# Ordering of the Vector engine's progress increments on `z_proc` when the second half's gate-input chunks begin

A Trainium2 kernel in raw Bass, reviewed for correctness before it was run.

## The reference

~~~python
import jax, jax.numpy as jnp
from jax import lax
import numpy as np
D_MODEL = 1024
BATCH = 1
SEQ = 1024
DEPTH = 2
N_HEADS_A = 8
HEAD_DIM = 64
WIDTH_A = N_HEADS_A * HEAD_DIM
N_IDX_HEADS = 8
IDX_DIM = 32
TOPK_MAX = 256
Q_BLOCK = 128
IDX_SCALE = (N_IDX_HEADS ** -0.5) * (IDX_DIM ** -0.5)
N_GROUPS_B = 8
GROUP_DIM_B = 64
WIDTH_B = N_GROUPS_B * GROUP_DIM_B
CHUNK = 128
IN_SPLITS = (WIDTH_A, HEAD_DIM, HEAD_DIM, N_IDX_HEADS * IDX_DIM, IDX_DIM, N_IDX_HEADS, WIDTH_B, WIDTH_B)
IN_WIDTH = WIDTH_A + 2 * HEAD_DIM + N_IDX_HEADS * IDX_DIM + IDX_DIM + N_IDX_HEADS + 2 * WIDTH_B
CONV_WIDTH = 31
D_FF = 4 * D_MODEL
ROPE_THETA = 10000.0
EPS = 1e-6
N_EVEN = (DEPTH + 1) // 2
N_ODD = DEPTH // 2
kernel_name = "hybrid_dsa_gmlp_conformer_block"
def rms_norm(x, g):
    xf = x.astype(jnp.float32)
    y = xf * lax.rsqrt(jnp.mean(xf * xf, axis=-1, keepdims=True) + EPS)
    return (y * g.astype(jnp.float32)).astype(x.dtype)
def rope(x, positions):
    d = x.shape[-1]
    half = d // 2
    inv_freq = ROPE_THETA ** (-jnp.arange(half, dtype=jnp.float32) * 2.0 / d)
    ang = positions.astype(jnp.float32)[..., None] * inv_freq
    cos = jnp.cos(ang)[:, :, None, :]
    sin = jnp.sin(ang)[:, :, None, :]
    xf = x.astype(jnp.float32)
    x1, x2 = xf[..., :half], xf[..., half:]
    out = jnp.concatenate([x1 * cos - x2 * sin, x2 * cos + x1 * sin], axis=-1)
    return out.astype(x.dtype)
def split_columns(z, sizes):
    outs, start = [], 0
    for s in sizes:
        outs.append(z[..., start:start + s])
        start += s
    return outs
def dsa_attention(q, k, v, qi, ki, wi):
    B, S = q.shape[0], q.shape[1]
    topk = min(TOPK_MAX, S // 4)
    nb = S // Q_BLOCK
    key_pos = jnp.arange(S)
    ki32 = ki.astype(jnp.float32)
    def to_blocks(a):
        return a.reshape((B, nb, Q_BLOCK) + a.shape[2:]).swapaxes(0, 1)
    def block_fn(args):
        blk, qb, qib, wib = args
        t = blk * Q_BLOCK + jnp.arange(Q_BLOCK)
        causal = key_pos[None, :] <= t[:, None]
        logits = jnp.einsum('bqhe,bse->bqhs', qib.astype(jnp.float32), ki32)
        score = jnp.einsum('bqh,bqhs->bqs', wib.astype(jnp.float32), jax.nn.relu(logits))
        score = jnp.where(causal[None], score, -jnp.inf)
        _, idx = lax.top_k(score, topk)
        k_sel = jax.vmap(lambda kk, ii: kk[ii])(k, idx)
        v_sel = jax.vmap(lambda vv, ii: vv[ii])(v, idx)
        valid = idx <= t[None, :, None]
        att = jnp.einsum('bqhd,bqkd->bqhk', qb.astype(jnp.float32),
                         k_sel.astype(jnp.float32)) * (HEAD_DIM ** -0.5)
        att = jnp.where(valid[:, :, None, :], att, -jnp.inf)
        p = jax.nn.softmax(att, axis=-1)
        out = jnp.einsum('bqhk,bqkd->bqhd', p, v_sel.astype(jnp.float32))
        return out.astype(qb.dtype)
    out = lax.map(block_fn, (jnp.arange(nb), to_blocks(q), to_blocks(qi), to_blocks(wi)))
    return out.swapaxes(0, 1).reshape(B, S, -1)
def spatial_gating(uv, g_v, w_s, b_s):
    B, S = uv.shape[0], uv.shape[1]
    u, vv = uv[..., :WIDTH_B], uv[..., WIDTH_B:]
    vv = rms_norm(vv, g_v)
    vv = vv.reshape(B, S // CHUNK, CHUNK, N_GROUPS_B, GROUP_DIM_B)
    w = w_s * jnp.tril(jnp.ones((CHUNK, CHUNK), dtype=w_s.dtype))[None]
    sv = jnp.einsum('gij,bcjgd->bcigd', w, vv) + b_s.T[None, None, :, :, None]
    return u * sv.reshape(B, S, WIDTH_B)
def even_layer(x, positions, g_norm, w_in, g_q, g_k, g_kidx, g_vb, w_s, b_s, w_out):
    B, S, _ = x.shape
    h = rms_norm(x, g_norm)
    z = h @ w_in
    q, k, v, qi, ki, wi, u, vb = split_columns(z, IN_SPLITS)
    q = rope(rms_norm(q.reshape(B, S, N_HEADS_A, HEAD_DIM), g_q), positions)
    k = rope(rms_norm(k, g_k)[:, :, None, :], positions)[:, :, 0]
    qi = rope(qi.reshape(B, S, N_IDX_HEADS, IDX_DIM), positions)
    ki = rope(rms_norm(ki, g_kidx)[:, :, None, :], positions)[:, :, 0]
    wi = wi * IDX_SCALE
    a_out = dsa_attention(q, k, v, qi, ki, wi)
    b_out = spatial_gating(jax.nn.gelu(jnp.concatenate([u, vb], axis=-1)), g_vb, w_s, b_s)
    return x + jnp.concatenate([a_out, b_out], axis=-1) @ w_out
def odd_layer(x, g_norm, w_pw1, w_dw, b_dw, g_conv, w_pw2):
    h = rms_norm(x, g_norm)
    z = h @ w_pw1
    y = z[..., :D_MODEL] * jax.nn.sigmoid(z[..., D_MODEL:])
    y = lax.conv_general_dilated(
        y, w_dw[:, None, :].astype(y.dtype), window_strides=(1,),
        padding=[(CONV_WIDTH - 1, 0)], dimension_numbers=('NWC', 'WIO', 'NWC'),
        feature_group_count=D_MODEL) + b_dw
    y = jax.nn.silu(rms_norm(y, g_conv))
    return x + y @ w_pw2
def channel_mixer(x, g_norm, w1, w2):
    h = rms_norm(x, g_norm)
    return x + jnp.square(jax.nn.relu(h @ w1)) @ w2
def setup_inputs(seed: int = 0) -> dict:
    key = jax.random.key(seed)
    ks = jax.random.split(key, 24)
    f32 = jnp.float32
    nrm = lambda k, shape, scale: jax.random.normal(k, shape, f32) * scale
    gain = lambda k, shape: 1.0 + 0.05 * jax.random.normal(k, shape, f32)
    x = jax.random.normal(ks[0], (BATCH, SEQ, D_MODEL), f32)
    offs = jax.random.randint(ks[1], (BATCH, 1), 0, 1024, dtype=jnp.int32)
    positions = (offs + jnp.arange(SEQ, dtype=jnp.int32)[None, :]).astype(jnp.int32)
    return {
        "x": x,
        "positions": positions,
        "ev_g_norm": gain(ks[2], (N_EVEN, D_MODEL)),
        "ev_w_in": nrm(ks[3], (N_EVEN, D_MODEL, IN_WIDTH), D_MODEL ** -0.5),
        "ev_g_q": gain(ks[4], (N_EVEN, HEAD_DIM)),
        "ev_g_k": gain(ks[5], (N_EVEN, HEAD_DIM)),
        "ev_g_kidx": gain(ks[6], (N_EVEN, IDX_DIM)),
        "ev_g_vb": gain(ks[7], (N_EVEN, WIDTH_B)),
        "ev_w_s": nrm(ks[8], (N_EVEN, N_GROUPS_B, CHUNK, CHUNK), 0.5 * CHUNK ** -0.5),
        "ev_b_s": 1.0 + nrm(ks[9], (N_EVEN, N_GROUPS_B, CHUNK), 0.05),
        "ev_w_out": nrm(ks[10], (N_EVEN, WIDTH_A + WIDTH_B, D_MODEL), (WIDTH_A + WIDTH_B) ** -0.5),
        "od_g_norm": gain(ks[11], (N_ODD, D_MODEL)),
        "od_w_pw1": nrm(ks[12], (N_ODD, D_MODEL, 2 * D_MODEL), D_MODEL ** -0.5),
        "od_w_dw": nrm(ks[13], (N_ODD, CONV_WIDTH, D_MODEL), CONV_WIDTH ** -0.5),
        "od_b_dw": nrm(ks[14], (N_ODD, D_MODEL), 0.01),
        "od_g_conv": gain(ks[15], (N_ODD, D_MODEL)),
        "od_w_pw2": nrm(ks[16], (N_ODD, D_MODEL, D_MODEL), D_MODEL ** -0.5),
        "ff_g_norm": gain(ks[17], (DEPTH, D_MODEL)),
        "ff_w1": nrm(ks[18], (DEPTH, D_MODEL, D_FF), D_MODEL ** -0.5),
        "ff_w2": nrm(ks[19], (DEPTH, D_FF, D_MODEL), 0.5 * D_FF ** -0.5),
    }
def reference(x, positions, ev_g_norm, ev_w_in, ev_g_q, ev_g_k, ev_g_kidx, ev_g_vb,
              ev_w_s, ev_b_s, ev_w_out, od_g_norm, od_w_pw1, od_w_dw, od_b_dw,
              od_g_conv, od_w_pw2, ff_g_norm, ff_w1, ff_w2):
    for layer in range(DEPTH):
        i = layer // 2
        if layer % 2 == 0:
            x = even_layer(x, positions, ev_g_norm[i], ev_w_in[i], ev_g_q[i], ev_g_k[i],
                           ev_g_kidx[i], ev_g_vb[i], ev_w_s[i], ev_b_s[i], ev_w_out[i])
        else:
            x = odd_layer(x, od_g_norm[i], od_w_pw1[i], od_w_dw[i], od_b_dw[i],
                          od_g_conv[i], od_w_pw2[i])
        x = channel_mixer(x, ff_g_norm[layer], ff_w1[layer], ff_w2[layer])
    return x
_drawn_inputs = setup_inputs
def setup_inputs(seed=0):
    import zlib
    import numpy as np
    out = dict(_drawn_inputs(seed))
    spreads = {}
    factors = {'ev_g_q': 8.0,
     'ev_g_k': 8.0,
     'ev_g_kidx': 5.064,
     'ev_g_vb': 7.143,
     'od_b_dw': 6.855,
     'ev_b_s': 4.107,
     'od_g_norm': 3.249,
     'od_g_conv': 3.043}
    for name, (base, spread) in spreads.items():
        noise = np.random.default_rng([zlib.crc32(name.encode()), seed]).standard_normal(out[name].shape)
        drawn = base * np.exp(spread * noise) if base else spread * noise
        out[name] = __import__('jax').numpy.asarray(drawn.astype(out[name].dtype))
    for name, factor in factors.items():
        out[name] = (out[name] * factor).astype(out[name].dtype)
    return out
~~~

## The kernel before

This version failed with a semaphore race:

~~~text
SemaphoreRace: Activation (I-15227) waits for semaphore $135 z_proc >= 20, which can be met by DVE (I-20041) (incremented it to 20) and also by DVE (I-20043) (incremented it to 21): on hardware the wait may pass after either.
~~~

Parts that the change does not touch are left out, as marked.

~~~python
from contextlib import ExitStack
import numpy as np
import concourse.bass as bass
from concourse import mybir
ALU = mybir.AluOpType
ACT = mybir.ActivationFunctionType
F32 = mybir.dt.float32
F32R = mybir.dt.float32r
I32 = mybir.dt.int32
AX_X = mybir.AxisListType.X
P = 128
SEQ = 1024
D = 1024
KT = D // P
HALF = 512
HT = HALF // P
HEADS, HD = 8, 64
IH, ID = 8, 32
TOPK = 256
ROUNDS = TOPK // 8
GROUPS, GD = 8, 64
IDX_SCALE = (IH ** -0.5) * (ID ** -0.5)
CONV = 31
EPS = 1e-6
K0, V0, QI0, WI0 = 0, 96, 160, 416
KH = HD // 2 + ID // 2
C0 = 424
CHUNK_COLS = [C0, 512, 512, 512]
KV, QC, UC, VC = range(4)
ORDER = ((KV, QC, UC, VC), (KV, UC, VC, QC))
NSTEP = 32
NEG = -1e30
TAKEN = -3e38
G_EV, G_FF0, G_OD, G_CONV, G_FF1, B_DW = range(6)
ZB = 16
WOUT, FF0, PW1, PW2, FF1 = ZB, ZB + 8, ZB + 72, ZB + 88, ZB + 96
EARLY = (2, 3, 6, 7)
NBLOCK = ZB + 160
STAGES = [("wout", 0, WOUT, 8), ("ff0", 0, FF0, 64), ("wout", 1, WOUT, 8), ("pw1", 0, PW1, 16),
          ("ff0", 1, FF0, 64), ("pw1", 1, PW1, 16),
          ("pw2", 0, PW2, 8), ("ff1", 0, FF1, 64), ("pw2", 1, PW2, 8), ("ff1", 1, FF1, 64)]
FIRST = {}
# ... lines 43 to 46 left out
NUNIT = _n
AHEAD = 3
NORM_AT, Q_AT = (3, 2), 6
CAT_AT = ((2, 5), (1, 4))
LAST_CAT_AT = 7
# ... lines 52 to 57 left out
IN_FLIGHT = (4, 2)
KEYS_TURN = {(5, 3): 0, (6, 1): 1, (6, 7): 2, (7, 6): 3, (19, 1): 4, (20, 1): 5, (21, 1): 6, (22, 1): 7}
QI_TURN = {(5, 5): 2, (7, 0): 3, (20, 4): 4, (24, 0): 5}
LOGIT_PLAN = {7: 8, 8: 6, 9: 2, **{at: 3 for at in range(21, 31)}, 31: 2}
LATE = 6
QI_LATE = {25: 6, 27: 7}
TOPK_PLAN = {9: 2, 10: 2, 11: 2, 24: 1, 25: 1}
TOPK_BESIDE = (12, 13, 14, 15, 20, 21, 22, 23)
LEFT_OUT = P // 8
assert sum(TOPK_PLAN.values()) + len(TOPK_BESIDE) == LEFT_OUT
TOPK_ALONE = (26, 26, 27, 27, 28, 29, 30, 31)
TOPK_BEHIND = [4 * LEFT_OUT + 2 * n for n in range(len(TOPK_ALONE), ROUNDS - LEFT_OUT)]
TOPK_HEADS = [n % 3 == 0 and n // 3 < len(TOPK_BEHIND) for n in range(64)]
STEPS_01 = 2 * (LEFT_OUT + ROUNDS)
X_SQUARES = {4: (0, 1), 5: (2, 3, 4), 6: (5, 6, 7)}
SPATIAL_AT = {13: 0, 14: 1, 15: 2, 18: 3, 25: 4, 26: 5, 27: 6, 28: 7}
Q_FIRST = (28, 6)
SLOTS_AT = {(s, k): 3 * (s - 29) + n for s in range(29, 32) for n, k in enumerate((-1, 3, 6)) if 3 * (s - 29) + n < HEADS}
QI_ROTATE = {3: 2, 5: 3, 18: 4, 20: 5, 27: 6, 28: 7}
Q_ROTATE = {7: 0, 11: 1, 29: 2, 31: 3}
LOGIT_TILES = [(t, h, c0, min(c0 + HALF, P * (t + 1))) for t in range(2, 8) for h in range(IH)
# ... lines 79 to 127 left out
TR = transposition_groups()
CATS = [n for key, n in TR.items() if key[0] == "cat"]
LOGITS = [0, 0, 0]
for _t in range(2, 8):
    LOGITS.append(LOGITS[-1] + IH * ((_t + 4) // 4))
UPS = {("ff0", 0): 0, ("ff0", 1): 32, ("ff1", 0): 64, ("ff1", 1): 96}
CONV_IN = {("ff0", 1): "conv0", ("ff1", 0): "conv1"}
CONSTS = 3
CONSTS_IN = 16 * 5
CREDIT = 2
CONV_BANK = 4
CONV_ORDER = [(k, ct) for group in ((0, 1, 2), (3, 4, 5), (6, 7)) for k in range(CONV) for ct in group]
CONV_UNITS = 48
# ... lines 141 to 151 left out
def build(nc, x_t, positions, inv_freq, weights, gains, g_head, g_vb, w_s, b_s, w_dw, out_t):
    with ExitStack() as ctx:
# ... lines 154 to 157 left out
        KB = 1024
# ... lines 159 to 253 left out
        psum = nc.alloc_psum_tensor("psum", [P, 8, HALF], F32)
# ... lines 255 to 269 left out
        def sem(name):
            return ctx.enter_context(nc.semaphore(name))
# ... lines 272 to 296 left out
        z_read = sem("z_read")
        z_proc = sem("z_proc")
        z_sq = sem("z_sq")
        r_up = sem("r_up")
# ... lines 301 to 340 left out
        PREPS = ["z0", "z1", "ff0_0", "pw1_0", "ff0_1", "pw1_1", "ff1_0", "ff1_1"]
        PREP = {name: n for n, name in enumerate(PREPS)}
        STATS = ["z0", "z1", "ff0_0", "pw1_0", "ff0_1", "pw1_1", "conv0", "ff1_0", "conv1", "ff1_1"]
        STAT = {name: n for n, name in enumerate(STATS)}
        BCS = [s for s in STATS if s[0] != "z"]
        BC = {name: n for n, name in enumerate(BCS)}
        OPERAND = {("ff0", 0): (h_buf, hid_buf), ("pw1", 0): (h_buf, None), ("ff0", 1): (hid_buf, h_buf),
# ... lines 348 to 462 left out
        def _(pe):
# ... lines 464 to 511 left out
            def turn_keys(t):
                pe.wait_ge(z_proc, 16 * (t // 4) + t % 4 + 1)
                k_stack, ki_stack = stacks_of(t)
                transpose_group(("k", t, 0), lambda bank: [
# ... lines 516 to 535 left out
            def spatial(t):
                pe.wait_ge(z_proc, step_of(VC, t) + 1)
                if t == 0:
                    pe.wait_ge(ws_up, 1)
# ... lines 540 to 713 left out
        def _(pool):
# ... lines 715 to 741 left out
            T = nc.gpsimd.tensor_tensor
# ... lines 743 to 765 left out
            def queries(s, t):
                pool.wait_ge(z_read, s + 1)
                pool.wait_ge(z_sq, t + 1)
                link(T(q_tok[:, t], q_tok[:, t], gh[:, None, 0:HD].broadcast_to([P, HEADS, HD]), ALU.mult))
                pool.wait_ge(z_proc, s + 1)
                link(nc.gpsimd.tensor_scalar(r_q[:, t, :], r_q[:, t, :], 1.0 / HD, EPS, ALU.mult, ALU.add))
                link(T(r_q[:, t, :], r_q[:, t, :], minus_half[:], ALU.pow))
# ... lines 773 to 893 left out
        def _(act):
# ... lines 895 to 929 left out
            def evacuate(s):
# ... lines 931 to 936 left out
                if c == KV:
                    if t >= 2:
                        act.wait_ge(z_proc, s - 1)
                    if t >= 5:
                        act.wait_ge(qi_done, t - 4)
# ... lines 942 to 950 left out
                elif c == QC:
                    act.wait_ge(z_proc, s if j else s - 3)
                    if t == 4:
                        act.wait_ge(spat_up, 8)
# ... lines 955 to 959 left out
                else:
                    if t:
                        act.wait_ge(spat_up, t)
                    act.wait_ge(z_proc, s)
                    link(nc.scalar.activation(qz[:], src, ACT.Gelu_apprx_tanh, scale=r))
                    nc.scalar.activation(src, qz[:], ACT.Square, accum_out=vsum[:, t % 2:t % 2 + 1]
# ... lines 966 to 984 left out
            def relu(n):
                t, h, c0, c1 = LOGIT_TILES[n]
                if n in (LOGITS[2], LOGITS[4]):
                    act.wait_ge(z_proc, t // 4 * 16 + 4)
                act.wait_ge(logit_up, n + 1)
                if n >= 2:
# ... lines 991 to 1207 left out
        def _(dve):
            V = nc.vector
# ... lines 1210 to 1273 left out
            for k in range(KT):
                prep_low(k, k, x_slot[0][k], h_buf, G_EV)
            for k in range(KT):
                add_x_squares(0, k)
            dve.wait_ge(rope_in, 32)
            link(V.tensor_copy(pos_f, pos_i[:]))
            ang = qz[:, 0:8 * KH].rearrange("p (t f) -> p t f", t=8)
            turns = tmp[:].rearrange("p a n -> p (a n)")[:, 0:16 * KH].rearrange("p (a t f) -> p a t f", a=2, t=8)
            link(V.tensor_tensor(ang, inv_f[:, None, :].broadcast_to([P, 8, KH]),
                                 pos_f[:, :, None].broadcast_to([P, 8, KH]), ALU.mult))
            TWO_PI = 2 * np.pi
            C1 = 6.28125
            C2 = float(np.float32(np.round((TWO_PI - C1) * 2 ** 19) / 2 ** 19))
            C3 = float(np.float32(TWO_PI - C1 - C2))
            MAGIC = 1.5 * 2 ** 23
            tables = rope_tables[:]
            V.tensor_scalar(turns[:, 0], ang, float(1 / TWO_PI), 0.0, ALU.mult, ALU.add)
            link(V.tensor_scalar(turns[:, 1], ang, float(1 / TWO_PI), 0.25, ALU.mult, ALU.add))
            rms_x(0)
            link(V.tensor_scalar(turns, turns, MAGIC, None, ALU.add))
            link(V.tensor_scalar(turns, turns, MAGIC, None, ALU.subtract))
            for a in range(2):
                ins = V.scalar_tensor_tensor(out=rope_tables[:, a], in0=turns[:, a], scalar=-C1, in1=ang,
                                             op0=ALU.mult, op1=ALU.add)
            link(ins)
            link(V.scalar_tensor_tensor(out=tables, in0=turns, scalar=-C2, in1=tables, op0=ALU.mult, op1=ALU.add))
            link(V.scalar_tensor_tensor(out=tables, in0=turns, scalar=-C3, in1=tables, op0=ALU.mult, op1=ALU.add))
            link(V.tensor_scalar(cos, cos, float(np.pi / 2), None, ALU.add))
            V.tensor_scalar(tables, tables, 3.1415925, -3.1415925, ALU.min, ALU.max).then_inc(rope_arg, 1)
            dve.wait_ge(consts_in, CONSTS_IN)
            dve.wait_ge(consts_up, CONSTS)
            dve.wait_ge(limit_up, 1)
            def process_keys(s, t, n):
                dve.wait_ge(z_read, s + 1)
                z = zt[:, t % 3]
                V.tensor_scalar(w_idx[t % 4], z[:, WI0:WI0 + IH], -IDX_SCALE if t == 2 else IDX_SCALE, None, ALU.mult)
                x, g = (a.rearrange("p (a d) -> p a d", a=2) for a in (z[:, K0:V0], gh[:, HD:HD + 2 * KH]))
                dve.wait_ge(r_up, n + 1)
                for m, at in enumerate((slice(0, HD // 2), slice(HD // 2, KH))):
                    ins = V.scalar_tensor_tensor(out=x[:, :, at], in0=x[:, :, at], scalar=r_k[:, t % 2, m:m + 1],
                                                 in1=g[:, :, at], op0=ALU.mult, op1=ALU.mult)
                link(ins)
                y, other = (tmp[:, m, 0:2 * KH].rearrange("p (a d) -> p a d", a=2) for m in range(2))
                c, s = cos[:, t, :], sin[:, t, :]
                V.tensor_tensor(y, x, c[:, None, :].broadcast_to([P, 2, KH]), ALU.mult)
                V.tensor_tensor(other[:, 0], x[:, 1], s, ALU.mult)
                link(V.tensor_tensor(other[:, 1], x[:, 0], s, ALU.mult))
                V.tensor_tensor(y[:, 0], y[:, 0], other[:, 0], ALU.subtract)
                link(V.tensor_tensor(y[:, 1], y[:, 1], other[:, 1], ALU.add))
                if t >= 2:
                    dve.wait_ge(tr_up, TR["k", t - 2, 0] + 1)
                k_stack, ki_stack = stacks_of(t)
                stacks = [(k_stack[:].rearrange("p n (a d) -> p n a d", a=2), y[:, :, 0:HD // 2], 4),
                          (ki_stack[:].rearrange("p n (a d) -> p n a d", a=2), y[:, :, HD // 2:KH], 3)]
                for stack, src, _ in stacks:
                    ins = V.tensor_copy(stack[:, 0:2], src[:, None].broadcast_to([P, 2, 2, src.shape[2]]))
                link(ins)
                for stack, src, end in stacks:
                    d = src.shape[2]
                    ins = V.tensor_tensor(stack[:, 2:end], src[:, None].broadcast_to([P, end - 2, 2, d]),
                                          stack[:, 0:end - 2].bitcast(F32), ALU.subtract)
                ins.then_inc(z_proc, 1)
            def process_queries(s, t, beside):
                dve.wait_ge(z_sq, t + 1)
                V.tensor_reduce(r_q[:, t, :], qz[:].rearrange("p (n d) -> p n d", n=HEADS), AX_X, ALU.add
                                ).then_inc(z_proc, 1)
                for job in beside:
                    job()
            def process_v(s, t, n, beside):
                for job in beside:
                    job()
                dve.wait_ge(r_up, n + 1)
                V.scalar_tensor_tensor(out=qz[:], in0=qz[:], scalar=r_v[:, t % 2:t % 2 + 1], in1=gvb[:],
                                       op0=ALU.mult, op1=ALU.mult).then_inc(z_proc, 1)
            def gate_v(t):
                dve.wait_ge(spat_up, t + 1)
                groups = psum[:, 7, :].rearrange("p (g d) -> p g d", g=GROUPS)
                link(V.tensor_tensor(groups, groups, bs[:][:, :, None].broadcast_to([P, GROUPS, GD]), ALU.add))
                V.tensor_tensor(b_tok[:, t, :], b_tok[:, t, :], psum[:, 7, :], ALU.mult).then_inc(spat_used, 1)
            def index_scores(n):
                t, h, c0, c1 = LOGIT_TILES[n]
                dve.wait_ge(logit_relu, n + 1)
                scores = score[t][:, ::-1] if t == 2 else score[t][:]
                sums = psum[:, 6:8, :].rearrange("p b n -> p (b n)") if t >= LATE else scores
                dst, src, w = (scores if h == IH - 1 else sums)[:, c0:c1], relu_of(n)[:, 0:c1 - c0], w_idx[t % 4][:, h:h + 1]
                if h == 0:
                    ins = V.tensor_scalar(dst, src, w, None, ALU.mult)
                else:
                    dve.wait_ge(logit_used, n if t < 4 else n - 1)
                    ins = V.scalar_tensor_tensor(out=dst, in0=src, scalar=w, in1=sums[:, c0:c1], op0=ALU.mult, op1=ALU.add)
                ins.then_inc(logit_used, 1)
                if n + 1 == LOGITS[t + 1]:
                    dve.wait_ge(logit_used, n + 1)
                    last = scores[:, P * t:P * (t + 1)]
                    link(V.tensor_tensor(last, last, tri[:], ALU.add))
            def topk_maxima(z, tiles, done):
                if not isinstance(done, int) or done:
                    wait_apart(dve, topk_step, done - (len(tiles) - 1) + z, passed_v)
                V.max(top8[z], score[tiles[z]][:]).then_inc(topk_step, 1)
            def topk_take(z, tiles, done):
                s = score[tiles[z]][:]
                wait_apart(dve, topk_step, done + 1 + z, passed_v)
                if tiles[z] == 2:
                    n = done // 4 * 8
                    link(V.tensor_tensor(top8[z], top8[z], limit[:, n:n + 8], ALU.min))
                V.match_replace(out=s, in_to_replace=top8[z], in_values=s, imm_value=TAKEN).then_inc(topk_step, 1)
            def topk(tiles, done):
                for step in (topk_maxima, topk_take):
                    for z in range(len(tiles)):
                        step(z, tiles, done)
            def topk_in_parts(tiles, done):
                return [lambda step=step, z=z: step(z, tiles, done)
                        for step in (topk_maxima, topk_take) for z in range(len(tiles))]
            def split_queries(t):
                dve.wait_ge(q_done, t + 1)
                if t % 4:
                    dve.wait_ge(tr_up, TR["q", t - 1, 1] + 1)
                stack = stack_of(t)
                link(V.tensor_scalar(stack[:, :, 0, :], q_tok[:, t], -(HD ** -0.5), None, ALU.mult))
                V.scalar_tensor_tensor(out=stack[:, :, 1, :], in0=q_tok[:, t], scalar=-(HD ** -0.5),
                                       in1=stack[:, :, 0, :].bitcast(F32), op0=ALU.mult, op1=ALU.subtract
                                       ).then_inc(q_split, 1)
            def cat(t, g):
                j, n = t % 4, TR["cat", t, g]
                dve.wait_ge(cat_hi, 2 * t + g + 1)
                cols = slice(j * P, (j + 1) * P)
                V.tensor_tensor(hid_buf[:, 1, branch_rows(g), cols],
                                psum[:, 4 + n % 3, :].rearrange("p (k n) -> p k n", k=4),
                                hid_buf[:, 0, branch_rows(g), cols].bitcast(F32), ALU.subtract
                                ).then_inc(cat_lo, 1)
            def normalise(t):
                dve.wait_ge(exp_up, 8 * t + 8)
                link(V.reciprocal(r_inv, row_sum[t % 2]))
                dve.wait_ge(pv_up, 8 * t + 8)
                V.tensor_tensor(a_tok_of(t)[:].rearrange("p (n d) -> p n d", n=HEADS),
                                psum[:, 7, :].rearrange("p (n d) -> p n d", n=HEADS),
                                r_inv[:, :, None].broadcast_to([P, HEADS, HD]), ALU.mult).then_inc(att_norm, 1)
            def mask(t):
                if t >= 2:
                    dve.wait_ge(topk_step, {2: 4 * LEFT_OUT, 3: STEPS_01, 4: STEPS_01 + 4 * ROUNDS
                                            }.get(t, STEPS_01 + 8 * ROUNDS))
                    if t == 2:
                        link(V.tensor_scalar(mask2[:], score[t][:, ::-1], 0.1 * NEG, -NEG, ALU.is_lt, ALU.mult))
                    else:
                        link(V.tensor_scalar(score[t][:], score[t][:], 0.9 * TAKEN, -NEG, ALU.is_gt, ALU.mult))
            def attention_slot(a, half=0):
                t, h = a // 8, a % 8
                n = P * (t + 1)
                dve.wait_ge(qk_up, a + 1)
                if a >= IN_FLIGHT[half]:
                    dve.wait_ge(exp_up, a - IN_FLIGHT[half] + 1)
                logits, m = logits_of(a, n), bias_of(a)
                if t >= 2:
                    V.tensor_tensor_reduce(out=slot(s_buf, a, n), in0=logits,
                                           in1=(mask2 if t == 2 else score[t])[:], scale=1.0,
                                           scalar=-NEG, op0=ALU.add, op1=ALU.min, accum_out=m
                                           ).then_inc(qk_masked, 1)
                else:
                    V.tensor_reduce(m, logits, AX_X, ALU.min).then_inc(qk_masked, 1)
                if h == NORM_AT[half] and t % 4:
                    if t % 4 >= 2:
                        dve.wait_ge(cat_hi, 2 * (t - 1))
                    normalise(t - 1)
                for c in cats_at(half, a):
                    cat(*c)
                if h == Q_AT - 3 and t % 4 < 3:
                    split_queries(t + 1)
                for n in range(sum(TOPK_HEADS[:a]), sum(TOPK_HEADS[:a + 1])):
                    topk((3,), TOPK_BEHIND[n])
                if h == 7 and t % 4 < 3:
                    mask(t + 1)
            dve.wait_ge(rope_up, 1)
            rounds = 0
            for s in range(NSTEP):
                if s == 15:
                    rms_x(1)
                    for k in range(KT):
                        prep_low(KT + k, k, x_slot[1][k], h_buf, G_EV)
                if s == NSTEP - 4:
                    dve.wait_ge(z_up, NSTEP - 4)
                    split_queries(0)
                    V.tensor_scalar(tri_up[:], tri[:], -1.0, None, ALU.mult).then_inc(tri_made, 1)
                for _, _, kind, n in events(s):
                    if kind in ("logit", "slot"):
                        {"logit": index_scores, "slot": attention_slot}[kind](n)
                c, t = chunk_of(s), s // 16 * 4 + s % 4
                nth_rms = s // 16 * 8 + (c == VC) * 4 + s % 4
                beside = ()
                if s in TOPK_BESIDE:
                    beside = topk_in_parts((2, 3), 4 * rounds)
                    rounds += 1
                alone = [4 * LEFT_OUT + 2 * n for n, at in enumerate(TOPK_ALONE) if at == s]
                if alone and c == VC:
                    beside = topk_in_parts((3,), alone.pop())
                if c == KV:
                    process_keys(s, t, nth_rms)
                elif c == QC:
                    process_queries(s, t, beside)
                elif c == UC:
                    dve.wait_ge(z_read, s + 1)
                    dve.sem_inc(z_proc, 1)
                    for job in beside:
                        job()
                else:
                    if t % 4:
                        gate_v(t - 1)
                    process_v(s, t, nth_rms, beside)
                for k in X_SQUARES.get(s, ()):
                    add_x_squares(1, k)
                if s in (18, 28):
                    gate_v(3 if s == 18 else 7)
                for _ in range(TOPK_PLAN.get(s, 0)):
                    topk((2, 3), 4 * rounds)
                    rounds += 1
                for done in alone:
                    topk((3,), done)
            def attention(half):
                if half:
                    mask(4)
                for a in range(32 if half else HEADS, 32 * half + 32):
                    attention_slot(a, half)
                t = 4 * half + 3
                dve.wait_ge(cat_hi, 2 * t)
                normalise(t)
                cat(t, 1)
            def units(first, count, *jobs):
                def group(i):
                    for r in range(4):
                        for job in jobs:
                            if job:
                                job(i, r)
                with dve.Fori(0, count // 4) as i:
                    group(i)
            def add_residual(first, half):
                def job(i, r):
                    m = first + 4 * i + r
                    x = flat(xt[half], None, 4 * i + r)
                    dve.wait_ge(unit_up, m + 1)
                    if first >= 2 * KT:
                        dve.wait_ge(unit_read, m - KT)
                    V.tensor_tensor(x, x, psum[:, r, :], ALU.add).then_inc(unit_read, 1)
                return job
            def final(half, name, g, dst):
                n0 = KT * PREP[name]
                def job(i, r):
                    prep(n0, 4 * i + r, r % 2, flat(xt[half], None, 4 * i + r), dst, g)
                return job
            def convolve(half, first_step, end_step):
                for n in range(first_step, end_step):
                    k, ct = CONV_ORDER[n]
                    acc = psum[:, CONV_BANK + ct % 3, :]
                    if n >= 3:
                        dve.wait_ge(conv_step, CONV * KT * half + n - (2 if ct < 6 else 1))
                    if k == 0:
                        ins = V.tensor_scalar(acc, yflat(ct, 0), wdw[:, ct, 0:1], gain[:, B_DW, ct:ct + 1],
                                              ALU.mult, ALU.add)
                    else:
                        ins = V.scalar_tensor_tensor(out=c_buf[:, ct, :] if k == CONV - 1 else acc, in0=yflat(ct, k),
                                                     scalar=wdw[:, ct, k:k + 1], in1=acc, op0=ALU.mult, op1=ALU.add)
                    ins.then_inc(conv_step, 1)
            def conv_squares(half):
                def job(i, r):
                    n = 8 * half + 4 * i + r
                    dve.wait_ge(conv_sq, n + 1)
                    dve.wait_ge(conv_sum, CREDIT + n)
                    V.tensor_tensor(c_sum[:], c_sum[:], v_ring[:, r % 2], ALU.add).then_inc(conv_sum, 1)
                return job
            def swish_arg(half):
                def job(i, r):
                    k = 4 * i + r
                    n = 8 * half + k
                    dve.wait_ge(act_silu, CREDIT + n - 1)
                    V.scalar_tensor_tensor(out=u_ring[:, r % 2], in0=flat(c_buf, None, k), scalar=gflat(G_CONV, k),
                                           in1=conv_bc[:], op0=ALU.mult, op1=ALU.mult).then_inc(act_in, 1)
                return job
            def mlp(stage, half, following):
                first, ups = FIRST[stage, half], UPS[stage, half]
                name = name_of(stage, half)
                conv = CONV_IN.get((stage, half))
                conv_half = int(half == 0)
                rms_diag(name)
                rms_spread(name, rms_bc)
                if (stage, half) == ("ff0", 1):
                    dve.wait_ge(y_up, CREDIT + 9)
                if conv:
                    dve.wait_ge(y_up, CREDIT + 9 * (conv_half + 1))
                for q in range(4):
                    up, down = first + 16 * q, first + 16 * q + 8
                    def relu_scaled(i, r):
                        k = 4 * i + r
                        n = ups + 8 * q + k
                        dve.wait_ge(unit_up, up + k + 1)
                        dve.wait_ge(squared, CREDIT + n - 1)
                        V.scalar_tensor_tensor(out=t_ring[:, r % 2], in0=psum[:, r, :], scalar=0.0, in1=rms_bc[:],
                                               op0=ALU.max, op1=ALU.mult).then_inc(unit_read, 1)
                    def more_topk(part):
                        def job(i, r):
                            topk((4, 7) if q < 2 else (5, 6), STEPS_01 + 4 * (16 * q + 8 * part + 4 * i + r))
                        return job if (stage, half) == ("ff0", 0) else None
                    late = (stage, half) == ("ff1", 0)
                    if conv and q < 3:
                        for r in range(16):
                            done = 16 * q + r
                            if r < 8:
                                relu_scaled(r // 4, r % 4)
                            else:
                                add_residual(down, half)((r - 8) // 4, r % 4)
                            convolve(conv_half, len(CONV_ORDER) * done // CONV_UNITS,
                                     len(CONV_ORDER) * (done + 1) // CONV_UNITS)
                        continue
                    if late:
                        link(V.memset(c_sum[:], 0.0))
                    units(up, 8, relu_scaled, more_topk(0), conv_squares(1) if late else None)
                    if q == 3:
                        if late:
                            rms_diag(conv)
                            rms_spread(conv, conv_bc)
                        if following:
                            clear_sum()
                        if (stage, half) == ("ff0", 0):
                            split_queries(4)
                        units(down, 8, add_residual(down, half), final(half, *following) if following else None,
                              swish_arg(1) if (stage, half) == ("ff1", 0) else None, more_topk(1))
                    else:
                        units(down, 8, add_residual(down, half), more_topk(1))
            for name, half, _, count in STAGES:
                first = FIRST[name, half]
                if (name, half) == ("wout", 0):
                    attention(0)
                    dve.wait_ge(x_full, 16)
                if (name, half) == ("wout", 1):
                    attention(1)
                if name == "wout" and half == 0:
                    clear_sum()
                    residual, n0 = add_residual(first, half), KT * PREP["ff0_0"]
                    for m in range(9):
                        if m:
                            residual((m - 1) // 4, (m - 1) % 4)
                        for at, n in enumerate(late_logits(m) if m < 8 else range(4)):
                            if m < 8:
                                index_scores(n)
                            if m and at == 0:
                                prep_low(n0 + m - 1, m - 1, xt[half][:, m - 1, :], h_buf, G_FF0)
                            if m and at == 1:
                                add_squares(n0 + m - 1, (m - 1) % 2)
                elif name == "wout":
                    dve.wait_ge(x_full, 32)
                    clear_sum()
                    units(first, 8, add_residual(first, half), final(0, "pw1_0", G_OD, h_buf))
                elif name == "pw2":
                    clear_sum()
                    units(first, 8, add_residual(first, half),
                          final(half, f"ff1_{half}", G_FF1, OPERAND[name, half][1]))
                elif name == "pw1":
                    rms_diag(f"pw1_{half}")
                    rms_spread(f"pw1_{half}", rms_bc)
                    def scale_pair(part):
                        def job(i, r):
                            p = 8 * half + 4 * part + 2 * i + r // 2
                            dve.wait_ge(unit_up, first + 8 * part + 4 * i + r + 1)
                            dve.wait_ge(y_up, CREDIT + p + half)
                            V.tensor_tensor((t_ring, s_ring)[r % 2][:, r // 2], psum[:, r, :], rms_bc[:], ALU.mult
                                            ).then_inc(unit_read, 1)
                        return job
                    if half:
                        dve.wait_ge(hid_lo, CREDIT + 64)
                        link(V.memset(c_sum[:], 0.0))
                        units(first, 8, scale_pair(0), conv_squares(0))
                        rms_diag("conv0")
                        rms_spread("conv0", conv_bc)
                        units(first + 8, 8, scale_pair(1), swish_arg(0))
                    else:
                        units(first, 8, scale_pair(0))
                        clear_sum()
                        units(first + 8, 8, scale_pair(1), final(1, "ff0_1", G_FF0, hid_buf))
                else:
                    mlp(name, half, {("ff0", 1): ("pw1_1", G_OD, hid_buf)}.get((name, half)))
def kernel(**inputs):
    import concourse.bacc as bacc
    from concourse.bass_utils import run_bass_kernel_spmd
    x = np.asarray(inputs["x"])
    w_in = np.asarray(inputs["ev_w_in"])[0]
    def units_of(w):
        rows, cols = w.shape
        return w.reshape(rows // D, KT, P, cols // P, P).transpose(0, 3, 2, 1, 4)
    q, kvi, u, v = (w_in[:, 0:512], w_in[:, 512:936], w_in[:, 936:1448], w_in[:, 1448:1960])
    k, v_a, qi, ki, wi = np.split(kvi, np.cumsum([HD, HD, IH * ID, ID]), axis=1)
    kvi = np.concatenate([k[:, :HD // 2], ki[:, :ID // 2], k[:, HD // 2:], ki[:, ID // 2:], v_a, qi, wi,
                          np.zeros((D, 512 - C0), w_in.dtype)], axis=1)
    z_blocks = [units_of(np.ascontiguousarray(a))[0] for a in (kvi, q, u, v)]
    def mlp_blocks(layer):
        up = units_of(np.asarray(inputs["ff_w1"])[layer])[0].reshape(4, 8, P, KT, P)
        down = units_of(np.asarray(inputs["ff_w2"])[layer])
        return np.stack([up, down], axis=1).reshape(64, P, KT, P)
    pw1 = units_of(np.asarray(inputs["od_w_pw1"])[0])[0].reshape(2, 8, P, KT, P).transpose(1, 0, 2, 3, 4)
    weights = np.concatenate(z_blocks + [units_of(np.asarray(inputs["ev_w_out"])[0])[0], mlp_blocks(0),
                                         pw1.reshape(16, P, KT, P), units_of(np.asarray(inputs["od_w_pw2"])[0])[0],
                                         mlp_blocks(1)])
    gains = np.stack([np.asarray(a).reshape(KT, P).T for a in (
        inputs["ev_g_norm"][0], inputs["ff_g_norm"][0], inputs["od_g_norm"][0], inputs["od_g_conv"][0],
        inputs["ff_g_norm"][1], inputs["od_b_dw"][0])], axis=1)
# ... lines 1675 to 1692 left out
    args = [nc.dram_tensor(name, a.shape, mybir.dt.from_np(a.dtype), kind="ExternalInput").ap()
            for name, a in arrays.items()]
    out_t = nc.dram_tensor("out_t", (KT, P, SEQ), F32, kind="ExternalOutput").ap()
# ... lines 1696 to 1699 left out
~~~

## The change

Each of the 32 projection steps advances `z_proc` once on the Vector engine. The KV, QC and VC steps do it on completion of an engine instruction, and the UC steps do it with a bare `sem_inc`. The second half runs its chunks as KV, UC, VC, QC, so a bare increment now comes directly after the last key step's engine increment. The change makes the Vector engine wait for `z_proc >= s` at that boundary, so the value 20 can only mean that the keys of step 19 are finished.

~~~diff
--- before.py
+++ after.py
@@ -1470,8 +1470,10 @@
                 elif c == QC:
                     process_queries(s, t, beside)
                 elif c == UC:
                     dve.wait_ge(z_read, s + 1)
+                    if s % 16 == 4:
+                        dve.wait_ge(z_proc, s)
                     dve.sem_inc(z_proc, 1)
                     for job in beside:
                         job()
                 else:
~~~

## The check

The check is the build for the chip, then a run in the instruction-level simulator with its race detector on. The run must end, and the outputs must be finite and agree with the reference within bounds. The ways it can end:

A. it passes
B. a data race: two accesses to the same memory (SBUF, PSUM or DRAM) that nothing orders, a PSUM bank conflict among them
C. a semaphore race: a wait that different increments can meet, or an increment or clear that is not ordered with a wait and can change what the wait sees
D. deadlock or hang: instructions wait on each other for ever, whether the build finds the cycle, the simulator stops, or the run times out
E. NaN or inf turns up in an output or on the way
F. wrong values: finite, but they differ from the reference by more than the check allows
G. a read of memory that was never written or still holds another tile's data, or an access out of bounds
H. the build refuses the kernel: no space, an operand or instruction that the hardware rules do not allow, or a check of the builder such as low-precision accumulation
I. the chip stops the program with an error

## The review, before the run

**The reported race.** `process_keys` at s=19 ends in `ins.then_inc(z_proc, 1)`, which brings `z_proc` to 20. At s=20 the old code waited only for `z_read` and then ran `dve.sem_inc(z_proc, 1)`. The Trainium skill's PSUM page says that a sequencer instruction waits only for dispatch of earlier engine work, not for its completion. The bare increment could therefore land first. ScalarE's `relu(16)` waits for `t // 4 * 16 + 4` = 20 and could pass before the stacks were written.

**The new wait.** `s % 16 == 4` with `c == UC` holds only at s=20. Steps 0 to 19 give exactly 20 increments, so `wait_ge(z_proc, 20)` is reachable from work already issued. The increment to 21 is now ordered after 20. The PE's `turn_keys(7)`, which also needs 20, and `turn_keys(6)`, which needs 19, are covered as well.

**The same boundary in the first half (s=7 to 8).** This one is not guarded, but `LOGIT_PLAN` puts six `index_scores` before the `sem_inc` of s=8. From n=9 they wait on `logit_used`, whose increment comes from a Vector instruction issued after the `tensor_reduce` of s=7. That is safe.

**Other `z_proc` waits.**
- UC to VC (s=23 to 24): the sequencer increment precedes dispatch of the engine one. Safe.
- `spatial(t)` waits for 25 to 28, and `queries` in the second half for 29 to 32. These are met by in-order Vector completions. Safe.
- ScalarE's VC wait `z_proc >= s` at s=24 is met by the increment of s=23. `process_v` needs `r_up` first. Safe.

**`topk_step`, which the reordered run now reaches.** Only `topk_maxima` and `topk_take` are seen to increment it, and the first round skips its wait, so it starts at 0.
- `TOPK_PLAN` contributes 2+2+2+1+1 = 8 rounds and `TOPK_BESIDE` contributes 8.
- Each round makes four increments, so after s=25 the count is exactly 64.

At s=26, `TOPK_ALONE = (26, 26, 27, 27, ...)` makes `alone` equal to [64, 66]. With `ORDER[1] = (KV, UC, VC, QC)`, steps 24 to 27 are VC. So `beside = topk_in_parts((3,), alone.pop())` takes the last entry, 66.

`process_v` runs `beside` before anything else of its own in that step. `topk_maxima(0, (3,), 66)` then waits for `topk_step >= 66 - 0 + 0` = 66. The count is 64. The two increments that would raise it belong to `for done in alone: topk((3,), done)` with done=64, later on the same in-order engine. The Vector engine would wait on itself for ever.

The schedule fits the old order, KV, QC, UC, VC. There steps 26 and 27 were UC and ran both entries in order, while 28 to 31 were VC with one entry each, so `pop()` was harmless.

**A second misordering of the same kind.** At s=29, slot 0 runs `topk((3,), TOPK_BEHIND[0])`, which waits for 80. The `TOPK_ALONE` entries 74, 76 and 78 come later in program order. Fixing the `pop()` alone would not be enough.

**What could overturn this.** `wait_apart` is not shown. Every use passes a count of earlier steps, so it reads as a true wait. The earlier race at s=20 to 21 explains why step 26 had not been reported. Another race between s=21 and s=26 in the hidden schedule could come first.

**Buffers and numerics.** The change writes no data.
- `qz` in the second half is protected by `spat_up` and by `act.wait_ge(spat_up, 8)` at t=4.
- Logit tiles up to s=31 reach only n=47 (t ≤ 5), so the PSUM sums of `LATE` tiles do not meet `gate_v` in bank 7 there.
- There are no new shapes, dtypes or uninitialised reads.

**Least trusted place:** `alone.pop()` at s=26, inside a VC step.

Chances: A 5, B 4, C 9, D 77, E 1, F 2, G 1, H 1, I 0.

Forecast: D.

## The result

The version deadlocked.

~~~text
DeadlockException: Deadlock detected!
simulate(): machine quiescent with 6 timeline(s) still parked — deadlock:
  core 0 I-12348: parked on SemWait { wait: SyncWait { sync_type: semaphore, id: 134, ant_name: Some("z_read"), wait_mode: sem_ge_imm, wait_value: Some(28), wait_reg: None }, receive_overhead_ns: 8 }
  core 0 I-15335: parked on SemWait { wait: SyncWait { sync_type: semaphore, id: 143, ant_name: Some("logit_used"), wait_mode: sem_ge_imm, wait_value: Some(35), wait_reg: None }, receive_overhead_ns: 8 }
  core 0 I-15338: parked on DeviceAcquire { device: Engine { engine: Activation, component: WAIT_STAGE }, role: OTHER, parts: DeviceParts { mask: 65535, mode: 0 } }
  core 0 I-1612: parked on SemWait { wait: SyncWait { sync_type: semaphore, id: 135, ant_name: Some("z_proc"), wait_mode: sem_ge_imm, wait_value: Some(27), wait_reg: None }, receive_overhead_ns: 12 }
  core 0 I-20201: parked on SemWait { wait: SyncWait { sync_type: semaphore, id: 162, ant_name: Some("topk_step"), wait_mode: sem_ge_imm, wait_value: Some(66), wait_reg: None }, receive_overhead_ns: 11 }
  core 0 I-25177: parked on SemWait { wait: SyncWait { sync_type: semaphore, id: 125, ant_name: Some("lo_up"), wait_mode: sem_ge_reg, wait_value: None, wait_reg: Some("SP_tmp_288") }, receive_overhead_ns: 0 }
  Core 0: DVE waits for an instruction of its own.
  The program has branches, so an instruction said to be still to come may never run.
  Core 0: DVE is stuck at I-20201 (EventSemaphore, just before kernel.py:1372): topk_step (Sem162) is 64 and must be >= 66. DVE I-20202 (Max, kernel.py:1372) would add 1, but comes 1 instruction after this wait, on the same engine; 159 more instructions would add to it.
  Core 0: SP is stuck at I-25177 (FusedRegOps, just before kernel.py:392): lo_up (Sem125) is 32 and must be >= 33. PL I-12425 (TensorTensor, kernel.py:733) would add 1, but comes 49 instructions after I-12348, where PL is stuck; 163 more instructions would add to it.
  Core 0: ACT is stuck at I-15335 (Activation, kernel.py:994): logit_used (Sem143) is 34 and must be >= 35. DVE I-20216 (TensorScalarPtr, kernel.py:1363) would add 1, but comes 10 instructions after I-20201, where DVE is stuck; 45 more instructions would add to it.
  Core 0: PL is stuck at I-12348 (EventSemaphore, just before kernel.py:789): z_read (Sem134) is 27 and must be >= 28. ACT I-15341 (Activation, kernel.py:965) would add 1, but comes 3 instructions after I-15335, where ACT is stuck; 4 more instructions would add to it.
[cut]
~~~

## The repair

A later version passed the same check. Against the failing version:

~~~diff
--- before.py
+++ after.py
@@ -61,19 +61,19 @@
 LOGIT_PLAN = {7: 8, 8: 6, 9: 2, **{at: 3 for at in range(21, 31)}, 31: 2}
 LATE = 6
 QI_LATE = {25: 6, 27: 7}
 TOPK_PLAN = {9: 2, 10: 2, 11: 2, 24: 1, 25: 1}
 TOPK_BESIDE = (12, 13, 14, 15, 20, 21, 22, 23)
 LEFT_OUT = P // 8
 assert sum(TOPK_PLAN.values()) + len(TOPK_BESIDE) == LEFT_OUT
 TOPK_ALONE = (26, 26, 27, 27, 28, 29, 30, 31)
 TOPK_BEHIND = [4 * LEFT_OUT + 2 * n for n in range(len(TOPK_ALONE), ROUNDS - LEFT_OUT)]
-TOPK_HEADS = [n % 3 == 0 and n // 3 < len(TOPK_BEHIND) for n in range(64)]
+TOPK_HEADS = [n % 2 == 0 and 0 <= n // 2 - 4 < len(TOPK_BEHIND) for n in range(64)]
 STEPS_01 = 2 * (LEFT_OUT + ROUNDS)
 X_SQUARES = {4: (0, 1), 5: (2, 3, 4), 6: (5, 6, 7)}
 SPATIAL_AT = {13: 0, 14: 1, 15: 2, 18: 3, 25: 4, 26: 5, 27: 6, 28: 7}
 Q_FIRST = (28, 6)
 SLOTS_AT = {(s, k): 3 * (s - 29) + n for s in range(29, 32) for n, k in enumerate((-1, 3, 6)) if 3 * (s - 29) + n < HEADS}
 QI_ROTATE = {3: 2, 5: 3, 18: 4, 20: 5, 27: 6, 28: 7}
 Q_ROTATE = {7: 0, 11: 1, 29: 2, 31: 3}
 LOGIT_TILES = [(t, h, c0, min(c0 + HALF, P * (t + 1))) for t in range(2, 8) for h in range(IH)
                for c0 in range(0, P * (t + 1), HALF)]
@@ -1458,19 +1458,19 @@
                         {"logit": index_scores, "slot": attention_slot}[kind](n)
                 c, t = chunk_of(s), s // 16 * 4 + s % 4
                 nth_rms = s // 16 * 8 + (c == VC) * 4 + s % 4
                 beside = ()
                 if s in TOPK_BESIDE:
                     beside = topk_in_parts((2, 3), 4 * rounds)
                     rounds += 1
                 alone = [4 * LEFT_OUT + 2 * n for n, at in enumerate(TOPK_ALONE) if at == s]
                 if alone and c == VC:
-                    beside = topk_in_parts((3,), alone.pop())
+                    beside = topk_in_parts((3,), alone.pop(0))
                 if c == KV:
                     process_keys(s, t, nth_rms)
                 elif c == QC:
                     process_queries(s, t, beside)
                 elif c == UC:
                     dve.wait_ge(z_read, s + 1)
                     if s % 16 == 4:
                         dve.wait_ge(z_proc, s)
                     dve.sem_inc(z_proc, 1)
~~~

## Which parts matter

Each of these was run through the same check:

- only the part of the repair at lines 70 to 70 (from `TOPK_HEADS = [n % 3 == 0 and n // 3 < len(TOPK_BEHIND) for n in range(`) of the failing version: deadlocked, as before
- only the part of the repair at lines 1467 to 1467 (from `beside = topk_in_parts((3,), alone.pop())`) of the failing version: deadlocked, as before

## Why

**The fault.** Two tables place the top-k rounds of tile 3 that run alone. In program order they do not run in the order of their counts. The Vector engine therefore waits for increments that it issues itself, later.

**How the message arises.** `topk_step` gains four per round of tiles (2, 3). `TOPK_PLAN` gives 2+2+2+1+1 = 8 rounds and `TOPK_BESIDE` gives 8. So the count is 16 × 4 = 64 when step 26 begins.

At s=26 `alone` is [64, 66], since `TOPK_ALONE` starts `(26, 26, ...)`. `ORDER[1] = (KV, UC, VC, QC)` makes steps 24 to 27 VC. `beside = topk_in_parts((3,), alone.pop())` takes the last entry, 66. In code order:

- Waiter, first: `process_v` runs its `beside` jobs. `topk_maxima(0, (3,), 66)` waits for 66 - 0 + 0 = 66.
- Holder, later in the same trip: `for done in alone: topk((3,), done)` with done=64, whose two steps would bring the count to 66.

Both are on DVE, so neither can move. The tool prints this: `topk_step (Sem162) is 64 and must be >= 66`. The Max directly behind the wait belongs to round 66 itself.

The other parked engines agree with step 26:

- The wait for `z_proc` 27 is the value the `process_v` of s=26 would produce.
- `logit_used` is 34 = 16 + 6 × 3, the logits planned through step 26.
- Pool and SP are stuck behind ACT, and ACT behind DVE.

**The second fault.** `TOPK_BEHIND` is 80, 82, ..., 94. The failing `TOPK_HEADS` is true at slots 0, 3, ..., 21. By `SLOTS_AT`, slots 0 to 7 fall in steps 29 to 31, and the step loop runs slots before that step's own `alone` entries. Through step 28 the count is 64 + 5 × 2 = 74. Slot 0 would wait for 80, while rounds 74, 76 and 78 come later on DVE.

**The repair.** `alone.pop(0)` puts round 64 in `beside` and leaves 66 for the loop at the end of the step. Step 27 then runs 68 and 70 in the same way.

The new `TOPK_HEADS` is true at slots 8, 10, ..., 22. These slots run in `attention(0)`, after the step loop has brought the count to 80. The last round ends at 96, just what `mask(3)` waits for (`STEPS_01`) at slot 23. The old spacing of three, started at slot 8, would reach slot 29, behind that wait (not run).

Each part alone deadlocked, so both are needed. Together they cure the fault: every round now follows the increments it waits for.

**The change itself.** `if s % 16 == 4: dve.wait_ge(z_proc, s)` does not cause the deadlock and stays in the passing version. The earlier run stopped at the `z_proc` race. This run got past it and reached step 26.

**Not settled.** The messages of the two partial runs are not shown. That `pop(0)` alone stops at slot 0 is arithmetic over `SLOTS_AT`, with `events` left out. Whether the passing version needs the new `z_proc` wait was not run.

## On a chip

It would hang a chip too, by the code: the increments that would meet the wait lie behind it in the same engine's instruction stream. The Trainium skill's page on debugging hangs lists unsatisfiable semaphore waits among the causes of a hang; no chip run is shown.

## The review in hindsight

The review was right in the letter, the place and the numbers. The deciding step was to list `alone` for s=26 as [64, 66], place step 26 in VC by `ORDER[1]`, and see that `pop()` takes 66 while the count is 64. The tool printed the same two numbers.

It also saw that "Fixing the `pop()` alone would not be enough". The run with only that line repaired deadlocked, which bears this out, though its message is not shown.

One statement goes beyond the evidence. "There steps 26 and 27 were UC" describes an earlier version of the schedule that is not shown. `ORDER[0]` has that order of chunks, but only for the first half. The verdict does not depend on it.

## What to carry to other kernels

When a race fix lets a run go further, trace the program past the repaired place: the next fault may already be there, as step 26 was here. When an order of steps and tables of step numbers together place work on one in-order engine, write down the counter before every job in the order of issue. A job that waits for a count raised only by a later job on the same engine can never start. Check every table that feeds the counter, since each half of this repair alone still deadlocked.
